# A change to a kernel

A Trainium2 kernel in raw Bass. Each change is traced through the code before it is run; then its result is given, and at the end why.

## The inputs

From the reference program:

~~~python
D_MODEL = 1024
BATCH = 1
SEQ = 256
DEPTH = 2
SC_WIDTH = D_MODEL // 2
SC_KERNEL = 3
MLA_HEADS = 8
MLA_NOPE = 64
MLA_ROPE = 32
MLA_V = 64
MLA_Q_RANK = 384
MLA_KV_RANK = 256
ROPE_BASE = 10000.0
Q_BLOCK = 128
IN_COLS = 3 * SC_WIDTH + MLA_Q_RANK + MLA_KV_RANK + MLA_ROPE
MIX_WIDTH = SC_WIDTH + MLA_HEADS * MLA_V
CONF_KERNEL = 31
CONF_WIDTH = D_MODEL
D_FF = 4 * D_MODEL
N_EVEN = (DEPTH + 1) // 2
N_ODD = DEPTH // 2
EPS = 1e-6
DEPTH_2 = 1
HEAD_DIM = 64
ROPE_THETA = 10000.0
NORM_EPS = 1e-6
NEG_INF = -1e30
DIFF_HEADS = 4
DIFF_V_DIM = 2 * HEAD_DIM
DIFF_WIDTH = DIFF_HEADS * DIFF_V_DIM
NSA_HEADS = 8
NSA_KV_GROUPS = 2
NSA_HEADS_PER_GROUP = NSA_HEADS // NSA_KV_GROUPS
NSA_WIDTH = NSA_HEADS * HEAD_DIM
KV_COLS = NSA_KV_GROUPS * HEAD_DIM
CMP_BLOCK = 32
CMP_STRIDE = 16
CMP_HIDDEN = 4 * HEAD_DIM
SLC_BLOCK = 64
SLC_TOPK = 16
WINDOW = 512
NSA_Q_BLOCK = 64
N_BRANCHES = 3
MIX_WIDTH_2 = DIFF_WIDTH + NSA_WIDTH
_drawn_inputs = setup_inputs
def setup_inputs(seed=0):
    out = dict(first_inputs(seed))
    for name, value in second_inputs(seed + 1).items():
        if name != "x":
            out[name + "_2"] = value
    return out
def setup_inputs(seed=0):
    import zlib
    import numpy as np
    out = dict(_drawn_inputs(seed))
    spreads = {}
    factors = {'even_q_norm': 8.0,
     'even_kv_norm': 7.534,
     'odd_b_pw1': 3.904,
     'odd_ln_b': 4.138,
     'lambda_q1_2': 200.0,
     'lambda_q2_2': 8.0,
     'lambda_k2_2': 8.0,
     'diff_subln_2': 3.244,
     'k_cmp_pos_2': 64.0,
     'v_cmp_pos_2': 4.585,
     'ffn_post_norm_2': 3.014,
     'lambda_k1_2': 8.0,
     'k_cmp_w1_2': 5.223,
     'k_cmp_w2_2': 5.025}
    for name, (base, spread) in spreads.items():
        noise = np.random.default_rng([zlib.crc32(name.encode()), seed]).standard_normal(out[name].shape)
        drawn = base * np.exp(spread * noise) if base else spread * noise
        out[name] = jnp.asarray(drawn.astype(out[name].dtype))
    for name, factor in factors.items():
        out[name] = (out[name] * factor).astype(out[name].dtype)
    return out
~~~

## The kernel

This version passes the check below. Parts that the changes do not touch are left out, as marked.

~~~python
from contextlib import ExitStack
import numpy as np
import concourse.bass as bass
from concourse import mybir
F32 = mybir.dt.float32
F32R = mybir.dt.float32r
BF16 = mybir.dt.bfloat16
I32 = mybir.dt.int32
ALU = mybir.AluOpType
ACT = mybir.ActivationFunctionType
AX = mybir.AxisListType.X
ds = bass.ds
P = 128
T = 256
M = T // P
D = 1024
KD = D // P
EPS = 1e-6
# ... lines 19 to 27 left out
FFT = 128
# ... lines 29 to 32 left out
HD = 64
DH = 4
LAM_INIT = 0.8 - 0.6 * float(np.exp(-0.3 * 0))
FF = 2816
FF_BLOCKS = FF // 256
# ... lines 38 to 52 left out
def shape_constants():
# ... lines 54 to 74 left out
    half = np.arange(1, FFT // 2)
# ... lines 76 to 111 left out
N_PIECES = _n
# ... lines 113 to 116 left out
    def link(self, ins):
        self.count += 1
        ins.then_inc(self.sem, 1)
        self.eng.wait_ge(self.sem, self.count if self.turn is None else self.turn * self.per + self.count)
# ... lines 121 to 126 left out
def two_blocks(nc, a, out):
    with ExitStack() as ctx:
# ... lines 129 to 131 left out
        def S(name):
            if name not in sems:
                sems[name] = ctx.enter_context(nc.semaphore(name))
            return sems[name]
# ... lines 136 to 139 left out
        act_hl = sb("act_hl", [P, KD, 2 * T], F32R)
        hl2 = sb("hl2", [P, 5, 2 * T], F32R)
        nrm = sb("nrm", [P, M, D])
        gain = [sb(f"gain{i}", [P, D]) for i in range(4)]
# ... lines 144 to 146 left out
        st = sb("st", [P, 192])
# ... lines 148 to 150 left out
        def AR(at, *dims, p=P, p0=0):
            n = int(np.prod(dims))
            v = arena[p0:p0 + p, at:at + n]
            if len(dims) == 2:
                return v.rearrange("p (a b) -> p a b", a=dims[0])
            if len(dims) == 3:
                return v.rearrange("p (a b c) -> p a b c", a=dims[0], b=dims[1])
            if len(dims) == 4:
                return v.rearrange("p (a b c d) -> p a b c d", a=dims[0], b=dims[1], c=dims[2])
            return v
# ... lines 161 to 179 left out
        taps_w = AR(4864, D, p=TAPS)
        rawb = AR(5888, 2048)
        sel_raw = AR(7936, 2, P)
        pq = AR(8192, 2, D)
        eg = AR(10240, 2, T)
        bias_pw1 = hl2[:, 0:2, :].rearrange("p a n -> p (a n)")
        bias_rest = hl2[:, 2:4, :].rearrange("p a n -> p (a n)")
        bias_pw2, bias_dw = bias_rest[:, 0:512], bias_rest[:, 512:1024]
        sel = hl2[:, 4, 0:2 * P].rearrange("p (i t) -> p i t", i=2)
# ... lines 189 to 191 left out
        nqt = [v.rearrange("p (a b d) -> p a b d", a=4, b=3) for v in (
            gain[0][:, 0:768], AR(7168, 768))]
# ... lines 194 to 202 left out
        t1, t2 = nrm[:, 0, :], nrm[:, 1, :]
        kcv = hl2[:, :, :].rearrange("p a b -> p (a b)")[:, 0:1088].rearrange("p (a i w) -> p a i w", a=2, i=2)
        vsel = nrm[:, 1, 0:512].rearrange("p (h d) -> p h d", h=8)
        pcT = nrm[:, 1, 512:768]
        pcm = nrm[:, 1, 768:1024].rearrange("p (m h n) -> p m h n", m=2, h=8)
        pc = nrm[:, 0, 0:256].rearrange("p (a h m n) -> p a h m n", a=2, h=4, m=2)
        hidrep = nrm[:, 0, 256:512].rearrange("p (c h n) -> p c h n", c=2, h=8)
        hid_kv = nrm[:, 0, 512:632]
        hidc, hidv = (hid_kv[:, 60 * i:60 * i + 60].rearrange("p (c n) -> p c n", c=2) for i in range(2))
        hid_th = nrm[:, 0, 640:760]
        hpre = nrm[0:67, 1, 512:1024].rearrange("p (a n) -> p a n", a=2)
        kcT = nrm[:, 0, 896:926]
# ... lines 215 to 217 left out
        cs1 = sb("cs1", [P, 2, M, ROPE])
        posi = sb("posi", [P, M], I32)
        lamn = sb("lamn", [P, 1])
        mask_id = sb("mask_id", [P, P], BF16)
        mask_neg = sb("mask_neg", [P, P], BF16)
        ssh = st[:, 144:148]
        ssx = st[:, 160:164]
        rs_post, rs_pre = st[:, 150:152], st[:, 152:154]
# ... lines 226 to 231 stand in the diff
        ss4, rs4 = st[:, 12:16], st[:, 16:20]
        mv = st[:, 20:24].rearrange("p (m c) -> p m c", m=2)
        bns = st[:, 24:48].rearrange("p (m h c) -> p m h c", m=2, h=2)
        ss8, rs8 = st[:, 48:56], st[:, 56:64]
        nmx = [st[:, 72 + 4 * i:76 + 4 * i] for i in range(2)]
        rsum = [st[:, 80 + 4 * i:84 + 4 * i] for i in range(2)]
        rinv = [st[:, 88 + 4 * i:92 + 4 * i] for i in range(2)]
        cf = [st[:, 96 + 4 * i:100 + 4 * i] for i in range(2)]
        lam4 = st[:, 106:110]
        cmx = st[:, 112:128]
        crs = st[:, 128:144]
# ... lines 243 to 250 left out
        ps = ctx.enter_context(nc.psum_tensor("ps", [P, 8, 512], F32))
        ACC, UP = 0, 4
        TURN_BANK = (ACC, ACC, ACC, ACC, UP, ACC)
# ... lines 254 to 266 left out
        def score_bank(u):
            return UP if u < DH else ACC + 2 - 2 * (u % 2)
# ... lines 269 to 329 left out
        with nc.Block() as block:
            @block.sync
            def _(sp):
# ... lines 333 to 340 left out
                def load_gain(s, src):
                    if s >= 4:
                        sp.wait_ge(S("gain_used"), s - 3)
                    sp.dma_start(gain[s % 4][:, :], src.partition_broadcast(P)).then_inc(S(f"gain{s % 4}"), 16)
# ... lines 345 to 347 left out
                for m in range(M):
                    sp.dma_start(x[:, m, :], a["x"][0, m * P:(m + 1) * P, :]).then_inc(S(f"x_in{m}"), 16)
# ... lines 350 to 352 left out
                def small(dst, src, sem="small"):
                    sp.dma_start(dst, src).then_inc(S(sem), 16)
# ... lines 355 to 362 left out
                sp.dma_start(posi[:, :], a["positions"][0].rearrange("(m p) -> p m", p=P),
                              allow_slow_non_contiguous=True).then_inc(S("small"), 16)
# ... lines 365 to 426 left out
                f0 = FIRST["ffn"]
                def gate_up(n, i, turn):
                    for h in range(2):
                        for g, w in enumerate((w_gate, w_up)):
                            load_in_loop(n + h, turn, 3, w[:, 4 * h:4 * h + 4, ds(i * 256, 256)], (256 * g, 256 * g + 256))
                gate_up(f0, 0, 0)
                with sp.Fori(1, FF_BLOCKS) as i:
                    gate_up(f0 - 1, i, i)
                    load_in_loop(f0 + 1, i, 3, w_down[:, ds((i - 1) * 2, 2), :])
                n = N_PIECES - 1
                sp.wait_ge(S("w_split"), n - FF_RING + 1)
                sp.dma_start(raw[slot_of(n)][:, :].rearrange("p (k n) -> p k n", k=2),
                             w_down[:, 2 * FF_BLOCKS - 2:2 * FF_BLOCKS, :]).then_inc(S(f"landed{slot_of(n)}"), 16)
# ... lines 440 to 446 left out
            def _(gp):
                me = Steps(gp, S("pool_step"))
                cursor = [0]
                def hi(n):
                    gp.wait_ge(S(f"landed{slot_of(n)}"), landed_at(n))
                    if n >= back(n):
                        gp.wait_ge(S("pe_piece"), n - back(n) + 1)
                    w = width_of(n)
                    gp.tensor_scalar(w_hi[slot_of(n)][:, 0:w], raw[slot_of(n)][:, 0:w], 1.0, 0.0,
                                     ALU.mult, ALU.add).then_inc(S("w_hi"), 1)
                def hi_until(n):
                    while cursor[0] <= min(n, N_PIECES - 1):
                        hi(cursor[0])
                        cursor[0] += 1
                def hi_in_loop(n, turn, per):
                    each = landed_at(n + per) - landed_at(n)
                    gp.wait_ge(S(f"landed{slot_of(n)}"), turn * each + landed_at(n))
                    gp.wait_ge(S("pe_piece"), turn * per + (n - back(n) + 1))
                    gp.sem_inc(S("pool_turn"), 1)
                    gp.tensor_scalar(w_hi[slot_of(n)][:, :], raw[slot_of(n)][:, :], 1.0, 0.0,
                                     ALU.mult, ALU.add).then_inc(S("w_hi"), 1)
                def rsqrt(dst, src, parts, sem):
                    for c0, c1, scale in parts:
# ... lines 470 to 476 stand in the diff
                    gp.wait_ge(S("ssq"), squares[0])
                    h = sums[:, 2 * m:2 * m + 1]
                    me.link(gp.tensor_scalar(h, h, sums[:, 2 * m + 1:2 * m + 2], eps, ALU.add, ALU.add))
                    gp.tensor_tensor(dst[:, m:m + 1], h, mhalf[:, 0:1], ALU.pow).then_inc(S("rstd"), 1)
                def next_eps(m):
                    squares[0] += 2
                    gp.wait_ge(S("ssq"), squares[0])
                    h, c = ssx[:, 2 * m:2 * m + 1], rs_pre[:, m:m + 1]
                    me.link(gp.tensor_scalar(h, h, ssx[:, 2 * m + 1:2 * m + 2], EPS, ALU.add, ALU.add))
                    me.link(gp.tensor_tensor(h, h, c, ALU.mult))
                    me.link(gp.tensor_tensor(h, h, c, ALU.mult))
                    me.link(gp.tensor_scalar(eps_next[:, m:m + 1], h, h, EPS, ALU.mult, ALU.mult))
                def bias_low(i, dst):
                    gp.wait_ge(S("bias_hi"), i + 1)
                    gp.wait_ge(S("w_hi"), cursor[0])
                    gp.tensor_tensor(dst[64:P, :], rawb[64:P, 1024 * i:1024 * i + 1024], dst[64:P, :].bitcast(F32),
                                     ALU.subtract).then_inc(S("bias_lo"), 1)
                    gp.wait_ge(S("bias_lo"), i + 1)
                def boundary(s, last):
# ... lines 496 to 498 left out
                    eps = [eps_next[:, m:m + 1] if s - 1 in SCALE_LATER else EPS for m in range(M)]
                    row_rsqrt(rs_post, ssh, 0, eps[0])
# ... lines 501 to 503 left out
                    else:
                        row_rsqrt(rs_pre, ssx, 0)
                    gp.wait_ge(S("normed"), all_normed - 2)
                    if s == 4:
                        hi_until(last + 3)
                        row_rsqrt(rs_post, ssh, 1, eps[1])
                        hi_until(last + 4)
                        row_rsqrt(rs_pre, ssx, 1)
                    else:
                        hi_until(last + 2)
                        row_rsqrt(rs_post, ssh, 1, eps[1])
                        if s in SCALE_LATER:
                            next_eps(1)
                        else:
# ... lines 518 to 526 stand in the diff
                rsqrt(rs4, ss4, [(0, 2, 1.0 / QR), (2, 4, 1.0 / KVR)], S("lat_rstd"))
                def mlp(n0, s):
                    hi_until(n0 + 3)
                    if s == 0:
                        gp.memset(rawb, 0.0).then_inc(S("bias_zero"), 1)
                    with gp.Fori(0, MLP_BLOCKS - 1) as i:
                        for j in range(4):
                            hi_in_loop(n0 + 4 + j, i, 4)
                    cursor[0] = n0 + 4 * MLP_BLOCKS
                    boundary(2 * s + 2, n0 + 4 * MLP_BLOCKS - 1)
                gp.wait_ge(S("w_hi"), cursor[0])
# ... lines 538 to 541 left out
                for m in range(M):
                    gp.wait_ge(S("ln_stats"), m + 1)
                    me.link(gp.tensor_scalar(ss[:, m:m + 1], mv[:, m, 1:2], EPS, None, ALU.add))
                    gp.tensor_tensor(rstd[:, m:m + 1], ss[:, m:m + 1], mhalf[:, 0:1], ALU.pow)\
# ... lines 546 to 548 left out
                gp.wait_ge(S("diff_ssq"), 1)
                rsqrt(rs8, ss8, [(0, 8, 1.0 / P)], S("diff_rstd"))
                cursor[0] = FIRST["w_out_2"] + 4
                gp.wait_ge(S("w_hi"), cursor[0])
                f0 = FIRST["ffn"]
                boundary(5, f0 - 1)
                with gp.Fori(0, FF_BLOCKS - 2) as i:
                    for j in range(3):
                        q = f0 + 3 + j
                        base = landed_at(q)
                        each = 32 if (q - f0 - 2) % 3 < 2 else 16
                        gp.wait_ge(S(f"landed{slot_of(q)}"), i * each + base)
                        gp.wait_ge(S("pe_piece"), i * 3 + (q - FF_RING + 1))
                        gp.sem_inc(S("pool_turn"), 1)
                        gp.tensor_scalar(w_hi[slot_of(q)][:, :], raw[slot_of(q)][:, :], 1.0, 0.0,
                                         ALU.mult, ALU.add).then_inc(S("w_hi"), 1)
                cursor[0] = f0 + 3 * (FF_BLOCKS - 1)
                hi_until(N_PIECES)
                row_rsqrt(rs_post, ssh, 0)
                row_rsqrt(rs_post, ssh, 1)
            @block.vector
            def _(dve):
                me = Steps(dve, S("dve_step"))
                link = me.link
                tt, stt, tsc = dve.tensor_tensor, dve.scalar_tensor_tensor, dve.tensor_scalar
# ... lines 574 to 595 left out
                def piece_done(n, turn=0, per=0):
                    dve.wait_ge(S("pe_piece"), turn * per + n + 1)
                def act_lo(src, k0, n, count, scale=1.0):
# ... lines 599 to 602 left out
                    else:
                        stt(dst, src, scale, high, ALU.mult, ALU.subtract).then_inc(S("act_lo"), 1)
                norms, rsts, outs, ssqs = [0], [0], [0], [0]
                his = [0]
                def next_rstd():
                    rsts[0] += 1
                    dve.wait_ge(S("rstd"), rsts[0])
                half = (slice(0, 512), slice(512, D))
                def gain_half(m, h):
                    return tt(nrm[:, m, half[h]], tall_out(ACC, m)[:, half[h]], gain[norms[0] % 4][:, half[h]], ALU.mult)
                def post_gain(m, h=None):
                    if m == 0:
                        g = norms[0]
                        dve.wait_ge(S("tile_out"), outs[0] + 1)
                        dve.wait_ge(S(f"gain{g % 4}"), 16 * (g // 4 + 1))
                        outs[0] += 1
                        gain_half(0, 1).then_inc(S("gained"), 1)
                        dve.wait_ge(S("ssq"), ssqs[0] + 1)
                        link(gain_half(0, 0))
                    else:
                        dve.wait_ge(S("ssq"), ssqs[0] + h + 1)
# ... lines 624 to 629 left out
                def pre_tile(m, g):
                    next_rstd()
                    ssqs[0] += 4 if g else 2
                    if m == 0:
                        dve.wait_ge(S(f"gain{g % 4}"), 16 * (g // 4 + 1))
                    for h in half:
                        stt(nrm[:, m, h], x[:, m, h], rs_pre[:, m:m + 1], gain[g % 4][:, h], ALU.mult, ALU.mult)\
                            .then_inc(S("normed"), 1)
                def post_add_pre(s, m, g):
                    next_rstd()
                    ssqs[0] += 4
                    if m == 0:
                        dve.wait_ge(S(f"gain{g % 4}"), 16 * (g // 4 + 1))
                    for i, h in enumerate(half):
                        stt(x[:, m, h], nrm[:, m, h], rs_post[:, m:m + 1], x[:, m, h], ALU.mult, ALU.add)\
                            .then_inc(S("x_new"), 1)
                        dve.wait_ge(S("x_new"), 4 * (s - 1) + 2 * m + i + 1)
                        stt(nrm[:, m, h], x[:, m, h], rs_pre[:, m:m + 1], gain[g % 4][:, h], ALU.mult, ALU.mult)\
                            .then_inc(S("normed"), 1)
                def low_tile(m, bank):
                    n = TILE_STEP[m]
                    for k0 in range(0, KD, n):
                        his[0] += 1
                        dve.wait_ge(S("act_hi"), his[0])
                        k = slice(k0, k0 + n)
                        tt(act_hl[:, k, T + m * P:T + (m + 1) * P], turned_part(bank, m, k0, n),
                           act_hl[:, k, m * P:(m + 1) * P].bitcast(F32), ALU.subtract).then_inc(S("act_lo"), 1)
                def boundary(s, last):
# ... lines 658 to 662 left out
                    else:
                        post_add(0)
                        pre_tile(0, g + 1)
                    post_gain(1, 0)
                    low_tile(0, TURN_BANK[s])
# ... lines 668 to 672 left out
                    else:
# ... lines 674 to 678 left out
                        pre_tile(1, g + 1)
                    low_tile(1, TURN_BANK[s])
                    if s in SCALE_LATER:
                        lo_half(last + 2, 0)
                    if s != 4:
                        lo_half(last + 2, 1)
                    norms[0] += 2
                    dve.sem_inc(S("gain_used"), 2)
                def rope(dst, src, cos, sin, ta, tb, half):
                    idx = (slice(None),) * (len(dst.shape) - 1)
                    first, second = idx + (slice(0, half),), idx + (slice(half, 2 * half),)
                    link(tt(ta, src, cos, ALU.mult))
# ... lines 691 to 702 stand in the diff
                dve.tensor_copy(col[:, 0, 0:VROWS], ps[:, ACC + 3, 0:VROWS]).then_inc(S("cols_read"), 1)
                dve.wait_ge(S("cols_read"), 1)
                lo_until(3)
                dve.wait_ge(S("small"), 16 * 12)
                posf, ang = rt[:, 0, 0:2], rt[:, 1:2, 0:32].rearrange("p o (m f) -> p (o m) f", m=2)
                link(dve.tensor_copy(posf, posi[:, :]))
                for m in range(M):
                    link(tsc(ang[:, m, :], cst[:, C_FREQ:C_FREQ + 16], posf[:, m:m + 1], None, ALU.mult))
                for i, quarter in enumerate((0.25, 0.0)):
                    turns = rt[:, 2 + i:3 + i, 0:32].rearrange("p o (m f) -> p (o m) f", m=2)
                    red = rt[:, 4 + i:5 + i, 0:32].rearrange("p o (m f) -> p (o m) f", m=2)
                    link(tsc(turns, ang, 1.0 / (2 * float(np.pi)), quarter, ALU.mult, ALU.add))
                    link(tsc(turns, turns, ROUND, -ROUND, ALU.add, ALU.add))
                    link(stt(red, turns, -TWO_PI[0], ang, ALU.mult, ALU.add))
                    link(stt(red, turns, -TWO_PI[1], red, ALU.mult, ALU.add))
                    link(stt(red, turns, -TWO_PI[2], red, ALU.mult, ALU.add))
                    link(tsc(red, red, float(np.pi) / 2 if i == 0 else 0.0, 3.1415925, ALU.add, ALU.min))
# ... lines 720 to 724 left out
                link(stt(rt[:, 6:8, :].rearrange("p a b -> p (a b)"), bc[:, 768:832], 1.0, bc[:, 832:896],
                         ALU.mult, ALU.mult, accum_out=lam4[:, 0:1]))
                stt(rt[:, 6:8, :].rearrange("p a b -> p (a b)"), bc[:, 896:960], 1.0, bc[:, 960:1024],
                    ALU.mult, ALU.mult, accum_out=lam4[:, 1:2]).then_inc(S("lam_sums"), 1)
                dve.wait_ge(S("lam_exp"), 1)
                link(tt(lamn[:, :], lam4[:, 3:4], lam4[:, 2:3], ALU.subtract))
                link(tsc(lamn[:, :], lamn[:, :], -LAM_INIT, None, ALU.add))
                link(dve.tensor_copy(mask_id[:, :], ident))
                dve.tensor_copy(mask_neg[:, :], causal).then_inc(S("mask"), 1)
                link(dve.memset(cx[:, :, 0:1], 0.0))
                link(dve.memset(cx[:, :, T + 1:T + 2], 0.0))
                def wide_sum(b, dst):
                    for j in range(2):
                        dve.wait_ge(S("half_copied"), 2 * b + j + 1)
                        c = slice(2 * j, 2 * j + 2)
                        ins = tt(dst[:, c, :], ps[:, UP + 2 * j:UP + 2 * j + 2, 0:T], ctmp[:, c, :], ALU.add)
# ... lines 741 to 744 left out
                for m in range(M):
                    stt(lat[:, m, 0:QR], ps[:, ACC + 2 * m, 0:QR], rs4[:, m:m + 1], bc[:, 0:QR], ALU.mult, ALU.mult)
                    stt(lat[:, m, QR:QR + KVR], ps[:, ACC + 2 * m + 1, 0:KVR], rs4[:, 2 + m:3 + m],
# ... lines 748 to 755 left out
                for i, (k, n) in enumerate(((0, 2), (2, 2), (4, 1))):
# ... lines 757 to 802 left out
                for j in range(4):
                    dve.wait_ge(S("k_turned"), j + 1)
                    dve.tensor_copy(kT1[0:QKD, 2 * j:2 * j + 2, :],
                                    ps[0:QKD, UP + j, :].rearrange("p (h t) -> p h t", h=2)).then_inc(S("kT"), 1)
# ... lines 807 to 893 left out
                for h in half:
                    for m in range(M):
                        dve.wait_ge(S("ln_rstd"), m + 1)
                        tsc(nrm[:, m, h], tall_out(ACC, m)[:, h], mv[:, m, 0:1], rstd[:, m:m + 1], ALU.subtract, ALU.mult)\
                            .then_inc(S("normed"), 1)
                lo_until(FIRST["pw2"] + 3)
                for j in range(4):
                    dve.wait_ge(S("z_tanh"), j + 1)
                    c = slice(2 * j, 2 * j + 2)
                    stt(zb[:, c, :], eb[:, c, :], 1.0, zb[:, c, :], ALU.add, ALU.mult).then_inc(S("silu"), 1)
# ... lines 904 to 1038 left out
                for t in range(DH + 2, HEADS + 2):
# ... lines 1040 to 1043 left out
                    if t == DH + 2:
# ... lines 1045 to 1048 left out
                        dve.tensor_copy(pcT, ps[:, UP + 3, 0:256]).then_inc(S("pcT"), 1)
# ... lines 1050 to 1052 left out
                    if t == DH + 3:
                        dve.tensor_reduce(ss8, sq, AX, ALU.add).then_inc(S("diff_ssq"), 1)
# ... lines 1055 to 1073 left out
                f0 = FIRST["ffn"]
                def silu_gate(i):
                    for j in range(2):
                        dve.wait_ge(S("ff_half"), 2 * i + j + 1)
                        dst = (gsum, usum)[j]
                        tt(dst, ps[:, UP + 2 * j:UP + 2 * j + 2, 0:T], htmp[:, 2 * j:2 * j + 2, :], ALU.add)\
                            .then_inc(S("ff_sum"), 1)
                    dve.wait_ge(S("ff_tanh"), i + 1)
                    link(stt(gsum, esum, 1.0, gsum, ALU.add, ALU.mult))
                    tt(hb[:, 0:2, :], gsum, usum, ALU.mult).then_inc(S("ff_hidden"), 1)
                def ff_lo(i, dst=hl2):
                    dve.wait_ge(S("ff_hi"), i + 1)
                    stt(dst[:, 0:2, T:2 * T], hb[:, 0:2, :], 0.5, dst[:, 0:2, 0:T].bitcast(F32), ALU.mult, ALU.subtract)\
                        .then_inc(S("ff_lo"), 1)
                lo_until(f0 + 2)
                silu_gate(0)
                lo_until(f0 + 3)
                ff_lo(0)
                with dve.Fori(0, FF_BLOCKS - 2) as i:
                    me.enter(i, 1)
                    lo(f0 + 4, i, 3)
                    lo(f0 + 5, i, 3)
                    silu_gate(i + 1)
                    lo(f0 + 6, i, 3)
                    ff_lo(i + 1)
                me.leave(FF_BLOCKS - 2)
                cursor[0] = f0 + 4 + 3 * (FF_BLOCKS - 2)
                lo_until(N_PIECES - 1)
                silu_gate(FF_BLOCKS - 1)
                ff_lo(FF_BLOCKS - 1, act_hl)
                post_gain(0)
                post_add(0)
                ssqs[0] += 2
                post_gain(1, 0)
                post_gain(1, 1)
                post_add(1)
            @block.scalar
            def _(act):
                me = Steps(act, S("act_step"))
                link = me.link
                f = act.activation
# ... lines 1115 to 1122 stand in the diff
                def act_high(src, k0, n, scale=1.0):
                    f(act_hl[:, k0:k0 + n, 0:T], src, ACT.Copy, scale=scale).then_inc(S("act_hi"), 1)
                turns, outs = [0], [0]
                def hi(n):
                    act.wait_ge(S(f"landed{slot_of(n)}"), landed_at(n))
                    act.wait_ge(S("pe_piece"), n - back(n) + 1)
                    act.wait_ge(S("w_hi"), n)
                    w = width_of(n)
                    f(w_hi[slot_of(n)][:, 0:w], raw[slot_of(n)][:, 0:w], ACT.Copy).then_inc(S("w_hi"), 1)
                def square(m, src, total, at=0):
                    f(junk[:, m, at:at + src.shape[1]], src, ACT.Square, scale=1.0 / D ** 0.5, accum_out=total)\
                        .then_inc(S("ssq"), 1)
                def post_square(m, h, last):
                    if m == 0 and h == 0:
                        outs[0] += 1
                        act.wait_ge(S("tile_out"), outs[0])
                    elif m == 0:
                        act.wait_ge(S("gained"), outs[0])
                    elif h == 0:
                        act.wait_ge(S("half_out"), outs[0])
# ... lines 1143 to 1145 left out
                def x_square(m, h):
                    square(m, x[:, m, 512 * h:512 * h + 512], ssx[:, 2 * m + h:2 * m + h + 1], 512 * h)
                def high_tile(m, bank):
                    n = TILE_STEP[m]
                    for k0 in range(0, KD, n):
                        turns[0] += 1
                        act.wait_ge(S("turned"), turns[0])
                        f(act_hl[:, k0:k0 + n, m * P:(m + 1) * P], turned_part(bank, m, k0, n), ACT.Copy)\
                            .then_inc(S("act_hi"), 1)
                def boundary(s, last):
                    post_square(0, 0, last)
                    post_square(0, 1, last)
                    for h in range(2):
                        act.wait_ge(S("x_new"), 4 * (s - 1) + h + 1)
                        x_square(0, h)
# ... lines 1161 to 1165 left out
                    for h in range(2):
                        act.wait_ge(S("x_new"), 4 * (s - 1) + h + 3)
                        x_square(1, h)
                    if s not in SCALE_LATER:
                        high_tile(1, TURN_BANK[s])
                    if s != 4:
                        for n in range(last + 3, min(last + 4, FIRST["ffn"] + 2) + 1):
                            hi(n)
                def high_of_turned(bank, pairs):
                    for j in range(pairs):
                        turns[0] += 1
                        act.wait_ge(S("turned"), turns[0])
# ... lines 1178 to 1185 stand in the diff
                hi(c)
                hi(c + 1)
                for i in range(2):
                    act.wait_ge(S("angles"), i + 1)
                    red = rt[:, 4 + i:5 + i, 0:32].rearrange("p o (m f) -> p (o m) f", m=2)
                    f(cs1[:, i, :, 16 * i:16 * i + 16], red, ACT.Sin).then_inc(S("sines"), 1)
                act.wait_ge(S("lam_sums"), 1)
                act.wait_ge(S("dve_step"), 1)
                f(lam4[:, 2:4], lam4[:, 0:2], ACT.Exp).then_inc(S("lam_exp"), 1)
                def wide_half(b):
                    piece_done(W_IN_WIDE[b] + 1)
                    for j in range(2):
                        if b:
                            act.wait_ge(S("wide_read"), 2 * b - 1 + j)
                        f(ctmp[:, 2 * j:2 * j + 2, :], ps[:, UP + 2 * j:UP + 2 * j + 2, T:2 * T], ACT.Copy)\
# ... lines 1201 to 1204 left out
                for c0, c1, i in ((0, QR, 0), (QR, QR + KVR, 2)):
                    for m in range(M):
                        f(lat[:, m, c0:c1], ps[:, ACC + 2 * m + i // 2, 0:c1 - c0], ACT.Square, accum_out=ss4[:, i + m:i + m + 1])\
# ... lines 1208 to 1211 left out
                for i, (k, n) in enumerate(((0, 2), (2, 2), (4, 1))):
                    act.wait_ge(S("lat_turned"), i + 1)
                    f(hl2[:, k:k + n, 0:T], turned(ACC, k, n), ACT.Copy).then_inc(S("lat_hi"), 1)
# ... lines 1215 to 1225 left out
                for m in range(M):
                    src = tall_out(UP, m).rearrange("p (h d) -> p h d", h=NH)
                    f(kf[:, m, :, 0:NOPE], src[:, :, 0:NOPE], ACT.Copy)
                    f(v1[:, m, :, :], src[:, :, NOPE:NOPE + VD], ACT.Copy).then_inc(S("kv_nope"), 1)
                for j in range(4):
                    act.wait_ge(S("q_turned"), j + 1)
                    f(qT[0:QKD, 2 * j:2 * j + 2, :], ps[0:QKD, ACC + j, :].rearrange("p (h t) -> p h t", h=2),
                      ACT.Copy, scale=float(QKD) ** -0.5).then_inc(S("qT"), 1)
# ... lines 1234 to 1242 left out
                for h in range(NH):
# ... lines 1244 to 1247 left out
                    for m in range(M):
                        ins = f(prob[h % 3][:, m, :], ps[:, b, m * T:(m + 1) * T], ACT.Exp, bias=nmx[b][:, m:m + 1],
                                accum_out=rsum[b][:, m:m + 1])
# ... lines 1251 to 1303 left out
                for b in range(4):
                    piece_done(FIRST["pw1"] + 2 * b + 1)
                    for m in range(M):
                        if b:
                            act.wait_ge(S("u"), 2 * b - 1 + m)
                        f(eg[:, m, :], ps[:, PW_BANKS[b][m], T:2 * T], ACT.Tanh, scale=0.5).then_inc(S("gate_tanh"), 1)
# ... lines 1310 to 1314 left out
                for k in range(KD):
# ... lines 1316 to 1318 left out
                    if k % 2:
# ... lines 1320 to 1322 left out
                        f(eb[:, k - 1:k + 1, :], zb[:, k - 1:k + 1, :], ACT.Tanh, scale=0.5).then_inc(S("z_tanh"), 1)
# ... lines 1324 to 1357 left out
                for j in range(4):
                    act.wait_ge(S("dqk_turned"), j + 1)
                    f(dqkT[:, 2 * j:2 * j + 2, :], ps[:, UP + j, :].rearrange("p (h t) -> p h t", h=2), ACT.Copy,
                      scale=HD ** -0.5 if j < 2 else 1.0).then_inc(S("dqkT"), 1)
# ... lines 1362 to 1365 left out
                def queries_turned(swap):
                    for j in range(2):
                        act.wait_ge(S("nq_turned"), 2 * swap + j + 1)
                        f((nqT, nqT_swap)[swap][:, 2 * j:2 * j + 2, :], ps[:, ACC + 2 + j, :].rearrange("p (h t) -> p h t", h=2), ACT.Copy,
                          scale=HD ** -0.5).then_inc(S("nqT"), 1)
                def diff_out(u):
                    act.wait_ge(S("att_out"), u + 1)
                    for m in range(M):
                        ins = f(od[:, 2 * u + m, :], ps[:, UP + 3, m * P:(m + 1) * P], ACT.Copy,
                                scale=rinv[u % 2][:, 2 * m:2 * m + 1])
                    ins.then_inc(S("od"), 1)
                HEADS = DH + NH
                def exponentials(u):
# ... lines 1379 to 1382 left out
                    for m, c in enumerate((slice(0, 128), slice(128, 384))):
                        for j in range(2):
                            k = 2 * m + j
                            ins = f(p2[b][:, j, c], ps[:, bank + j, c], ACT.Exp, bias=nmx[b][:, k:k + 1],
                                    accum_out=rsum[b][:, k:k + 1])
                    ins.then_inc(S("att_exp"), 1)
                def probs_turned(u):
# ... lines 1390 to 1394 left out
                    if u < DH:
                        f(pt2[u % 2][:, 0, :], ps[:, UP + 2, 0:384], ACT.Copy).then_inc(S("att_pT"), 1)
# ... lines 1397 to 1414 left out
                f(hid_th, ps[:, ACC + 1, 0:120], ACT.Tanh, scale=0.5).then_inc(S("hid_tanh"), 1)
# ... lines 1416 to 1437 left out
                f0 = FIRST["ffn"]
                def gate_half(i, turn):
# ... lines 1440 to 1451 left out
                    f(esum, gsum, ACT.Tanh, scale=0.5).then_inc(S("ff_tanh"), 1)
                def ff_hi(i, dst=hl2):
                    act.wait_ge(S("ff_hidden"), i + 1)
                    f(dst[:, 0:2, 0:T], hb[:, 0:2, :], ACT.Copy, scale=0.5).then_inc(S("ff_hi"), 1)
# ... lines 1456 to 1467 left out
            def _(pe):
                def mm(o, l, r, start, stop):
                    return pe.matmul(o, l, r, start=start, stop=stop, skip_group_check=True)
                def turn(o, src):
                    return pe.transpose(o, src, ident[0:src.shape[0], 0:src.shape[0]])
                def keep_warm(bank, n):
                    for _ in range(n):
                        mm(ps[:, bank, :], mask_id[:, :], mask_neg[:, :].unsqueeze(1).to_broadcast([P, 4, P]), True, True)
# ... lines 1476 to 1481 left out
                def wide(n, bank, lhs_k0, moving, first, last, k, cols, turn_=0, per=0, read=None, out=False):
# ... lines 1483 to 1502 left out
                    ins.then_inc(S("pe_piece"), 1)
                def tall(n, bank, lhs, lhs_k0, first, last, k, cols, turn_=0, per=0, tiles=range(M), free=True, half=None, apart=2, split=512, low_last=False):
                    if low_last:
                        pe.wait_ge(S("w_hi"), n + 1)
                    else:
                        arrived(n, turn_, per)
                    wh = w_hi[slot_of(n)][:, 0:k * cols].rearrange("p (k n) -> p k n", k=k)
                    wl = w_lo[slot_of(n)][:, 0:k * cols].rearrange("p (k n) -> p k n", k=k)
                    for parts in ((0, 2), (1,)) if low_last else ((0, 1, 2),):
                        if parts == (1,):
                            arrived(n, turn_, per)
                        for kk in range(k):
                            for m in tiles:
                                h = lhs[:, lhs_k0 + kk, m * P:(m + 1) * P]
                                l = lhs[:, lhs_k0 + kk, T + m * P:T + (m + 1) * P]
                                for part in parts:
                                    lt, w = ((h, wh), (h, wl), (l, wh))[part]
                                    for j, c0 in enumerate(range(0, cols, split)):
                                        if half is not None and j != half:
                                            continue
                                        c1 = min(cols, c0 + split)
                                        ins = mm(ps[:, bank + apart * m + j, 0:c1 - c0], lt, w[:, kk, c0:c1],
                                                 first and kk == 0 and part == 0, last and kk == k - 1 and part == 2)
                    if free:
                        ins.then_inc(S("pe_piece"), 1)
                    return ins
                def tall_by_tile(n, lhs, first=False, waits=None, turn_bank=None):
                    for j, (src, k0) in enumerate(lhs):
                        if waits and waits[j]:
                            pe.wait_ge(S(waits[j][0]), waits[j][1])
                        ins = tall(n + j, ACC, src, k0, first and j == 0, j == len(lhs) - 1, 2, 1024, tiles=(0,), free=False)
                    ins.then_inc(S("tile_out"), 1)
                    for h in range(2):
                        for j, (src, k0) in enumerate(lhs):
                            if h == 1 and j == len(lhs) - 1 and turn_bank is not None:
                                turn_m(turn_bank, 0)
                            ins = tall(n + j, ACC, src, k0, first and j == 0, j == len(lhs) - 1, 2, 1024, tiles=(1,),
                                       free=h == 1, half=h)
                        if h == 0:
                            ins.then_inc(S("half_out"), 1)
                normed, lows = [0], [0]
                def turn_m(bank, m):
                    for k in range(KD):
                        if k % 4 == 0:
                            normed[0] += 1
                            pe.wait_ge(S("normed"), normed[0])
                        ins = turn(turned_tile(bank, m, k // 4)[:, k % 4, :], nrm[:, m, k * P:(k + 1) * P])
# ... lines 1550 to 1553 left out
                def wide_by_tile(n, turn_bank, between=None, out=False, turn_late=True):
                    def by_tile(v, m):
                        return v.rearrange("p (a t) -> p a t", a=2)[:, :, m * P:(m + 1) * P]
                    def low_part(piece_, toks, cs):
                        h, wl = piece_ - n, pv_hl(w_lo, piece_)
                        for c in cs:
                            for kk in range(4):
                                ins = mm(ps[:, UP + c, toks], wl[:, kk, c * P:(c + 1) * P],
                                         act_hl[:, 4 * h + kk, toks], False, h == 1 and kk == 3)
                        return ins
                    for m in range(M):
                        if m == 1 and turn_late:
                            turn_m(turn_bank, 1)
                            keep_warm(turn_bank, 4)
                        for h in range(2):
                            pe.wait_ge(S("w_hi"), n + h + 1)
                            wh = pv_hl(w_hi, n + h)
                            for kk in range(4):
                                tile_lows(m, 4 * h + kk)
                                for c in range(4):
                                    ins = mm(by_tile(ps[:, UP + c, :], m), wh[:, kk, c * P:(c + 1) * P],
                                             by_tile(act_hl[:, 4 * h + kk, :], m), m == 0 and h == 0 and kk == 0, False)
# ... lines 1576 to 1583 left out
                    for c in range(4):
                        low_part(n, slice(P, T), (c,))
                        ins = low_part(n + 1, slice(0, T), (c,))
                        if c == 3:
                            ins.then_inc(S("pe_piece"), 2)
                        if out and c == 1:
                            ins.then_inc(S("front_out"), 1)
                def turn_normed(bank=ACC):
                    for k in range(KD):
                        for m in range(M):
                            if k == 0:
                                keep_warm(SPEC + 1, 10 if m == 0 else 4)
                            pe.wait_ge(S("normed"), normed[0] + 2 * (k // 4) + m + 1)
                            ins = turn(turned(bank, k, 1)[:, 0, m * P:(m + 1) * P], nrm[:, m, k * P:(k + 1) * P])
                        if k % 2:
                            ins.then_inc(S("turned"), 1)
# ... lines 1600 to 1607 stand in the diff
                wide_by_tile(W_IN_WIDE[0], ACC, turn_rows, turn_late=False)
                lows[0] += TILE_LOWS
                pe.wait_ge(S("cols_read"), 1)
                for j, (k, kn) in enumerate(TALL_K):
                    tall(FIRST["w_in_tall"] + j, ACC, act_hl, k, j == 0, j == 2, kn, A_COLS, split=QR)
                for b in (1, 2):
                    for h in range(2):
                        wide(W_IN_WIDE[b] + h, UP, 4 * h, act_hl, h == 0, h == 1, 4, 512,
                             read=("wide_read", 2 * b - 1, 2 * b) if h == 0 else None)
                    if b == 1:
                        pe.wait_ge(S("kpe"), 1)
                        for i, (k, kn) in enumerate(((0, 2), (2, 2), (4, 1))):
# ... lines 1620 to 1625 left out
                for j, (k, kn) in enumerate(UQ_K):
                    if j == 0:
                        pe.wait_ge(S("lat_lo"), 3)
                    tall(FIRST["w_uq"] + j, ACC, hl2, k, j == 0, j == 1, kn, NH * QKD)
                pe.wait_ge(S("wide_read"), 6)
                tall(FIRST["w_ukv"], UP, hl2, 3, True, True, 2, 1024)
# ... lines 1632 to 1639 left out
                for h in range(NH):
                    for m in range(M):
                        ins = turn(ps[0:QKD, UP + h // 2, (h % 2) * T + m * P:(h % 2) * T + (m + 1) * P], kf[:, m, h, :])
# ... lines 1643 to 1645 left out
                def probs_times_v(p):
# ... lines 1647 to 1651 left out
                    for k in range(M):
                        for j in range(2):
                            h = 2 * p + j
                            ins = mm(ps[64 * j:64 * j + 64, 4 + p % 2, 0:T], v1[:, k, h, :], probT[h % 4][:, k, :],
# ... lines 1656 to 1690 left out
                def mlp(n0, s):
# ... lines 1692 to 1694 left out
                    def up(n, i, per, turn_=None):
                        free = ("hidden", 2 * blocks + 2 * i + 1, 2 * blocks + 2 * i + 2)
# ... lines 1697 to 1731 left out
                def pw(b, h):
# ... lines 1733 to 1736 left out
                    ins.then_inc(S("pe_piece"), 1)
# ... lines 1738 to 1780 left out
                pw_part(n, 0, 1, PW_BANKS[0][1], (2,)).then_inc(S("pe_piece"), 1)
# ... lines 1782 to 1784 left out
                ins.then_inc(S("pe_piece"), 1)
# ... lines 1786 to 1848 left out
                def compress(q):
# ... lines 1850 to 1860 left out
                    ins.then_inc(S("pe_piece"), 1)
# ... lines 1862 to 1955 left out
                def compressed_kv():
                    pe.wait_ge(S("hidc"), 1)
                    pe.wait_ge(S("small"), 16 * 12)
# ... lines 1959 to 2002 left out
                keep_warm(ACC, 8)
# ... lines 2004 to 2008 left out
                keep_warm(UP + 2, 4)
                scores_of(DH + 2)
                turn_of(DH)
                for t in range(DH + 2, DH + NH + 1):
                    if t + 1 < DH + NH:
                        scores_of(t + 1)
                    if t == DH + 2:
                        turn_of(t - 1)
                        keep_warm(UP + 2, 4)
# ... lines 2018 to 2031 left out
                tall(FIRST["w_out_2"], ACC, act_hl, 0, True, False, 2, 1024)
                out_of_pair(NH // 2 - 1)
                lows[0] += 6
                tall_by_tile(FIRST["w_out_2"] + 1, [(act_hl, 2), (act_hl, 4), (act_hl, 6)],
                             waits=[None, None, ("act_lo", lows[0])], turn_bank=TURN_BANK[5])
                f0 = FIRST["ffn"]
                def gate_up(n, i, per):
                    free = ("ff_sum", 2 * i + 1, 2 * i + 2)
                    for h in range(2):
                        wide(n + h, UP, 4 * h, act_hl, h == 0, h == 1, 4, 512, i, per,
                             read=free if h == 0 else None, out=h == 1)
                wide_by_tile(f0, ACC, out=True)
# ... lines 2044 to 2055 stand in the diff
    from concourse import mybir as _mybir
    from concourse.bass_utils import run_bass_kernel_spmd as _run
    nc = _bacc.Bacc("TRN2", target_bir_lowering=False, num_devices=1)
    arrays = {name: _np.ascontiguousarray(v) for name, v in inputs.items()}
    arrays["shape_constants"] = shape_constants()
    aps = {name: nc.dram_tensor(f"in_{name}", v.shape, _mybir.dt.from_np(v.dtype), kind="ExternalInput").ap()
           for name, v in arrays.items()}
    result = nc.dram_tensor("result", (1, T, D), _mybir.dt.float32, kind="ExternalOutput").ap()
    two_blocks(nc, aps, result)
    r = _run(nc, [{f"in_{name}": v for name, v in arrays.items()}], core_ids=[0])
    return r.results[0]["result"]
~~~

## The check

Each version is built for the chip and then run in the instruction-level simulator with its race detector on. The run must end, and the outputs must be finite and agree with the reference within bounds. A version can fail by a data race, a semaphore race, a deadlock, NaN or inf, wrong values, a read of memory that it has not written, or a refusal by the build. The simulator fills memory that was never written with NaN and refuses most reads of bytes that still belong to an earlier tile.

## Change 1, to the kernel above

~~~diff
--- before.py
+++ after.py
@@ -226,6 +226,7 @@
         eps_next = st[:, 168:170]
         SCALE_LATER = (1, 3)
         junk = AR(0, M, D)
+        one_row = AR(2048, P, p=1)
         ss = st[:, 0:2]
         rstd = st[:, 2:4]
         mhalf = st[:, 4:12]
@@ -470,7 +471,10 @@
                         me.link(gp.tensor_scalar(src[:, c0:c1], src[:, c0:c1], scale, EPS, ALU.mult, ALU.add))
                     n = parts[-1][1]
                     gp.tensor_tensor(dst[:, 0:n], src[:, 0:n], mhalf[:, 0:n], ALU.pow).then_inc(sem, 1)
+                gp.memset(mask_id[:, :], 0.0)
+                gp.memset(mask_neg[:, :], 0.0).then_inc(S("blank"), 1)
                 me.link(gp.memset(mhalf, -0.5))
+                gp.memset(one_row, 1.0).then_inc(S("one_row"), 1)
                 squares = [0]
                 def row_rsqrt(dst, sums, m, eps=EPS):
                     squares[0] += 2
@@ -518,9 +522,15 @@
                             row_rsqrt(rs_pre, ssx, 1)
                         cursor[0] = min(last + 4, FIRST["ffn"] + 2) + 1
                         gp.wait_ge(S("w_hi"), cursor[0])
-                row_rsqrt(rs_pre, ssx, 0)
+                def first_rsqrt(m):
+                    gp.wait_ge(S("first_sq"), m + 1)
+                    gp.wait_ge(S("second_sq"), m + 1)
+                    h = ssx[:, 2 * m:2 * m + 1]
+                    me.link(gp.tensor_scalar(h, h, ssx[:, 2 * m + 1:2 * m + 2], EPS, ALU.add, ALU.add))
+                    gp.tensor_tensor(rs_pre[:, m:m + 1], h, mhalf[:, 0:1], ALU.pow).then_inc(S("rstd"), 1)
+                first_rsqrt(0)
                 hi_until(0)
-                row_rsqrt(rs_pre, ssx, 1)
+                first_rsqrt(1)
                 hi_until(FIRST["w_in_tall"] + 2)
                 cursor[0] = FIRST["mlp0"]
                 gp.wait_ge(S("lat_ssq"), 4)
@@ -691,12 +701,24 @@
                     link(tt(tb[first], src[second], sin[first], ALU.mult))
                     link(tt(tb[second], src[first], sin[second], ALU.mult))
                     return tt(dst, ta, tb, ALU.add)
-                pre_tile(0, 0)
+                def first_square(m):
+                    dve.wait_ge(S(f"x_in{m}"), 16)
+                    stt(junk[:, m, 512:D], x[:, m, 512:D], 1.0 / D, x[:, m, 512:D], ALU.mult, ALU.mult,
+                        accum_out=ssx[:, 2 * m + 1:2 * m + 2]).then_inc(S("second_sq"), 1)
+                def first_norm(m):
+                    next_rstd()
+                    for i, h in enumerate(half):
+                        dve.wait_ge(S("gain_row"), i + 1)
+                        stt(nrm[:, m, h], x[:, m, h], rs_pre[:, m:m + 1], ps[:, ACC + 2 + i, :], ALU.mult, ALU.mult)\
+                            .then_inc(S("normed"), 1)
+                first_square(0)
+                first_norm(0)
+                first_square(1)
                 low_tile(0, ACC)
+                first_norm(1)
                 lo_until(0)
-                pre_tile(1, 0)
+                low_tile(1, ACC)
                 lo_until(1)
-                low_tile(1, ACC)
                 norms[0] = 1
                 dve.sem_inc(S("gain_used"), 1)
                 dve.wait_ge(S("cols"), 1)
@@ -1115,8 +1137,9 @@
                 def small(dst, src, sem="small"):
                     act.dma_start(dst, src).then_inc(S(sem), 16)
                 small(cst[:, 0:P], a["shape_constants"][:, 0:P], "cst_in")
-                act.wait_ge(S("x_in0"), 16)
-                small(gain[0][:, :], a["sandwich_gains"][0, 0, :].partition_broadcast(P), "gain0")
+                small(gain[0][0:1, :], a["sandwich_gains"][0, 0:1, :], "gain0")
+                act.wait_ge(S("pool_step"), 1)
+                f(st[:, 171:172], mhalf[:, 0:1], ACT.Square)
                 his = [0]
                 def piece_done(n, turn=0, per=0):
                     act.wait_ge(S("pe_piece"), turn * per + n + 1)
@@ -1178,8 +1201,8 @@
                         act_high(turned(bank, 2 * j, 2), 2 * j, 2)
                 for m in range(M):
                     act.wait_ge(S(f"x_in{m}"), 16)
-                    for h in range(2):
-                        x_square(m, h)
+                    f(junk[:, m, 0:512], x[:, m, 0:512], ACT.Square, scale=1.0 / D ** 0.5, accum_out=ssx[:, 2 * m:2 * m + 1])\
+                        .then_inc(S("first_sq"), 1)
                 for m in range(M):
                     high_tile(m, ACC)
                 c = FIRST["w_in_conv"]
@@ -1600,8 +1623,17 @@
                     normed[0] += 4
                 def need_lows(n):
                     pe.wait_ge(S("act_lo"), n)
+                pe.wait_ge(S("blank"), 1)
+                keep_warm(UP + 3, 10)
+                pe.wait_ge(S("one_row"), 1)
+                pe.wait_ge(S("gain0"), 16)
+                for h in range(2):
+                    mm(ps[:, ACC + 2 + h, :], one_row, gain[0][0:1, 512 * h:512 * h + 512], True, True)\
+                        .then_inc(S("gain_row"), 1)
+                keep_warm(UP + 3, 6)
                 pe.wait_ge(S("cst_in"), 16)
                 turn_m(ACC, 0)
+                keep_warm(UP + 3, 4)
                 def turn_rows():
                     pe.wait_ge(S("rows_in"), 16 * 5)
                     turn(ps[:, ACC + 3, 0:VROWS], rows[0:VROWS, 0, :]).then_inc(S("cols"), 1)
@@ -2044,12 +2076,23 @@
                 gate_up(f0 + 2, 0, 0)
                 pe.wait_ge(S("ff_lo"), 1)
                 tall(f0 + 4, ACC, hl2, 0, True, False, 2, 1024)
-                with pe.Fori(1, FF_BLOCKS - 1) as i:
+                with pe.Fori(1, FF_BLOCKS - 2) as i:
                     gate_up(f0 + 2, i, 3)
                     pe.wait_ge(S("ff_lo"), i + 1)
                     tall(f0 + 4, ACC, hl2, 0, False, False, 2, 1024, i, 3)
+                gate_up(f0 + 2, FF_BLOCKS - 2, 3)
+                pe.wait_ge(S("ff_lo"), FF_BLOCKS - 1)
+                def ninth(m, half=None):
+                    return tall(N_PIECES - 2, ACC, hl2, 0, False, False, 2, 1024, tiles=(m,), free=False, half=half)
+                def tenth(m, half=None):
+                    return tall(N_PIECES - 1, ACC, act_hl, 0, False, True, 2, 1024, tiles=(m,), free=False, half=half)
+                ninth(0)
+                ninth(1, 0)
                 pe.wait_ge(S("ff_lo"), FF_BLOCKS)
-                tall_by_tile(N_PIECES - 1, [(act_hl, 0)])
+                tenth(0).then_inc(S("tile_out"), 1)
+                tenth(1, 0).then_inc(S("half_out"), 1)
+                ninth(1, 1).then_inc(S("pe_piece"), 1)
+                tenth(1, 1).then_inc(S("pe_piece"), 1)
 def kernel(**inputs):
     import numpy as _np
     import concourse.bacc as _bacc
~~~

### Trace

1. Hunks in order.
 - `one_row = AR(2048, P, p=1)`: arena columns 2048 to 2175, partition 0.
 - Pool start: memsets of `mask_id` and `mask_neg` (`blank`), and of `one_row` (semaphore `one_row`).
 - Pool: `first_rsqrt` replaces the two opening `row_rsqrt` calls; it waits on `first_sq` and `second_sq`.
 - VectorE: `first_square` and `first_norm` replace `pre_tile`; the low tiles and `lo_until` are reordered.
 - ScalarE: `gain0` loads one row; a `Square` goes into `st[:, 171:172]`; the opening squares cover half rows and raise `first_sq`.
 - TensorE: `keep_warm` on UP+3, and two matmuls into ACC+2 and ACC+3 (`gain_row`).
 - TensorE tail: the loop loses its last trip, and the last two down pieces are interleaved.

2. Masks. Does TensorE read `mask_id` before it is written? `gp.memset(mask_neg[:, :], 0.0).then_inc(S("blank"), 1)` follows the `mask_id` memset. Each Q7 core starts the second instruction after finishing its share of the first, and completion needs all eight cores (the Trainium skill, GPSIMD Engine Reference), so `blank` at 1 covers both. VectorE later overwrites the masks with `link(dve.tensor_copy(mask_id[:, :], ident))`. That copy stands after its `cols` wait. `cols` is raised in `turn_rows`, after all 20 new warming matmuls; matmuls complete in program order, so those reads are finished. Closed.

3. Gain broadcast. `one_row` is [1, 128] and `gain[0][0:1, ...]` is [1, 512], both from partition 0. Contraction 1 gives a [128, 512] output, one bank each. TensorE waits `one_row` at 1 and `gain0` at 16, so both operands are written. The product is 1.0 times the gain, with start true. Only row 0 of `gain[0]` is filled now: who reads rows 1 to 127? The only consumer of that first gain was `pre_tile(m, 0)`, and it is gone; `norms[0] = 1` sends the next use to `gain[1]`.

4. Reuse of `gain[0]`. Load s = 4 waits `gain_used` at 1. VectorE raises that after both `first_norm` calls, each of which waited `gain_row` at 1 and 2. TensorE's reads therefore precede the overwrite, and the later increments of `gain0` follow its first 16. Closed.

5. Banks ACC+2 and ACC+3. Does a transpose overwrite the gains before tile 1 is normalised? In `tall_by_tile`, `turn_m(turn_bank, 0)` runs while tile 1 still accumulates at `bank + apart * m + j`, which is ACC+2 and ACC+3. Tile 0 transposes must thus sit in ACC and ACC+1, leaving tile 1 the other two. Transposes of tile 0 wait `normed` 1 and 2; those of tile 1 wait 3 and 4. At 3, VectorE has finished reading ACC+2 and may be reading ACC+3, while TensorE writes only ACC+2. At 4, ACC+3 is read too. No bank collision. `turn_rows` writes ACC+3, and its place in `wide_by_tile` is left out.

6. UP+3 receives warming zeros. `wide_by_tile` starts each bank UP+c with start true at m = 0, h = 0, kk = 0, clearing the bank's bits, so tile 0 overwrites and tile 1's columns overwrite on first write. Nothing of the zeros is summed.

7. Opening sums. ScalarE puts half 0 in `ssx` column 2m with scale 1/sqrt(D) squared; VectorE puts half 1 in column 2m+1 with `1.0 / D`. Pool waits `first_sq` and `second_sq` at m+1, then adds both and EPS and raises to -0.5. The values match the old form. The operand from PSUM in `first_norm` is the only tensor input from there; x is in SBUF and `rs_pre` is a pointer scalar, so it is legal.

8. Counts. The old opening raised `ssq` four times. Pool's `squares` counted 2 + 2 and VectorE's `ssqs` 2 + 2. Now `ssq` is 0, `squares` stays 0 and `ssqs` stays 0, since `first_norm` adds nothing. At the first boundary Pool waits 2 and VectorE waits 1: consistent. `rstd` still rises twice and `next_rstd` is called twice.

9. `junk` halves: ScalarE writes columns 0 to 511 of a tile and VectorE 512 to 1023, disjoint. Later ScalarE writes follow through `second_sq`, `rstd` and `normed`. Column 171 of `st` meets no printed range (`eps_next` ends at 169); its source `mhalf` is complete once `pool_step` is 1, raised by the linked memset.

10. `one_row` against other arena users: the printed opening users are `junk` (0 to 2047) and later regions from 4864. The remaining arena views are left out, so an overlap with an early load cannot be decided.

11. Reordered VectorE. Can `low_tile(1, ACC)` before `lo_until(1)` close a cycle? It needs ScalarE's `act_hi`, which needs TensorE's tile 1 transposes. TensorE's high parts of tile 0 need `w_hi` 1 and 2, which Pool gives after `first_rsqrt(1)`; that needs `second_sq` at 2, raised before `low_tile(0, ACC)`. The final loop does `low_part(n, slice(P, T), ...)` and `low_part(n + 1, slice(0, T), ...)`. Only piece n's low for tokens 0 to 127 is left for the middle, and `lo_until(0)` precedes `low_tile(1)`. The exact middle lines are left out. No cycle appears.

12. Pool's `hi_until(0)` between the two rsqrts needs only piece 0 to land, so `first_norm(1)` gets its value. Closed.

13. Tail indices with FF_BLOCKS = 11. The loop now runs i = 1 to 8. Then `gate_up(f0 + 2, 9, 3)` takes pieces f0+29 and f0+30, the same as old trip 9. Down 9 is f0+4+27 = f0+31, and the last down piece is f0+32 = N_PIECES-1, so `ninth` on N_PIECES-2 is right. `ff_lo` at 10 covers block 9 and at 11 covers block 10.

14. Tail cycle. `ninth(0)` and `ninth(1, 0)` raise no `pe_piece` before the wait for `ff_lo` 11. Does block 10 need that count? Block 10's gate pieces bring `pe_piece` to f0+31, enough for `piece_done(f0+30)`. VectorE's `ff_lo(FF_BLOCKS - 1, act_hl)` writes `act_hl`, not `hl2`, so it need not wait for down 9. Weights of the last piece need the slot FF_RING back. The loop is one 3-piece trip and its slots repeat, so a ring of at least three frees piece f0+29 or earlier, already counted. ScalarE's last `ff_hi` lines are left out.

15. Tail sums. Tile 0 gets ninth then tenth whole; tile 1 half 0 gets both; half 1 gets both after `half_out`. Each (tile, half) takes each piece once, with start false. `pe_piece` rises twice, ending as before. ScalarE reads ACC and ACC+1 after `tile_out` and ACC+2 after `half_out`, while TensorE writes ACC+3. No collision, and `hl2` has no later writer.

16. Weighing: no printed line yields a fault. The riskiest new access is VectorE's reading of ACC+2 and ACC+3 beside the tile 1 transposes, closed by `pe.wait_ge(S("normed"), normed[0])`. Remaining doubt lies in the hidden arena map and ScalarE's last block. The forecast is a pass.

Verdict before the run: it passes the check (chance of passing: 82 in 100).

### Result

The version passed the check. It also gave the right result on a Trainium2 chip.

## Why change 1 passed

A near version failed with a semaphore race:

~~~text
SemaphoreRace: Activation (I-1899) increments semaphore 121:ssq from 2 to 3 and is not ordered after Pool (I-391)'s wait for it >= 2, which can be met by DVE (I-736) (incremented it to 1) and also by this update: on hardware the wait may pass after either.
~~~

From that version to this one:

~~~diff
--- before.py
+++ after.py
@@ -523,7 +523,13 @@
                         cursor[0] = min(last + 4, FIRST["ffn"] + 2) + 1
                         gp.wait_ge(S("w_hi"), cursor[0])
-                row_rsqrt(rs_pre, ssx, 0)
+                def first_rsqrt(m):
+                    gp.wait_ge(S("first_sq"), m + 1)
+                    gp.wait_ge(S("second_sq"), m + 1)
+                    h = ssx[:, 2 * m:2 * m + 1]
+                    me.link(gp.tensor_scalar(h, h, ssx[:, 2 * m + 1:2 * m + 2], EPS, ALU.add, ALU.add))
+                    gp.tensor_tensor(rs_pre[:, m:m + 1], h, mhalf[:, 0:1], ALU.pow).then_inc(S("rstd"), 1)
+                first_rsqrt(0)
                 hi_until(0)
-                row_rsqrt(rs_pre, ssx, 1)
+                first_rsqrt(1)
                 hi_until(FIRST["w_in_tall"] + 2)
                 cursor[0] = FIRST["mlp0"]
@@ -699,8 +705,7 @@
                     dve.wait_ge(S(f"x_in{m}"), 16)
                     stt(junk[:, m, 512:D], x[:, m, 512:D], 1.0 / D, x[:, m, 512:D], ALU.mult, ALU.mult,
-                        accum_out=ssx[:, 2 * m + 1:2 * m + 2]).then_inc(S("ssq"), 1)
+                        accum_out=ssx[:, 2 * m + 1:2 * m + 2]).then_inc(S("second_sq"), 1)
                 def first_norm(m):
                     next_rstd()
-                    ssqs[0] += 2
                     for i, h in enumerate(half):
                         dve.wait_ge(S("gain_row"), i + 1)
@@ -1197,5 +1202,6 @@
                 for m in range(M):
                     act.wait_ge(S(f"x_in{m}"), 16)
-                    x_square(m, 0)
+                    f(junk[:, m, 0:512], x[:, m, 0:512], ACT.Square, scale=1.0 / D ** 0.5, accum_out=ssx[:, 2 * m:2 * m + 1])\
+                        .then_inc(S("first_sq"), 1)
                 for m in range(M):
                     high_tile(m, ACC)
~~~

The place most easily broken was the opening sum of squares, now split between two engines: ScalarE sums columns 0 to 511 of each tile and VectorE columns 512 to 1023. The passing version gives each engine its own counter. ScalarE raises `first_sq`, VectorE raises `second_sq`, and Pool waits for both:

`gp.wait_ge(S("first_sq"), m + 1)`
`gp.wait_ge(S("second_sq"), m + 1)`

Each semaphore then has one incrementing engine, so the value m + 1 can only mean that this engine has finished tile m's half.

The near version raised one `ssq` from both engines (`x_square(m, 0)` on ScalarE, `.then_inc(S("ssq"), 1)` on VectorE) and Pool waited through `row_rsqrt` for 2. The message names that pair: an Activation increment of `ssq` from 2 to 3 is not ordered after Pool's wait for 2, which a DVE increment or that Activation update can meet. ScalarE can finish its half of tile 1 before VectorE finishes its half of tile 0; then 2 is reached with a half of tile 0 missing, and Pool would sum an unfinished column of `ssx`.

The deciding rule, that a wait must not be satisfiable by different unordered increments, comes from the message. In the original kernel ScalarE alone raised `ssq` here, in its own order.

The trace in hindsight. Step 7 decided it, with step 8 for the counts: it found both waits and matching values, though it did not say why two semaphores are needed rather than one, and step 16 named the gain banks as the riskiest access instead.

Step 14's count holds: "a ring of at least three frees piece f0+29 or earlier". The last piece is f0+32, so a ring of three frees exactly f0+29, and a larger ring an earlier piece. Step 11 has one false clause: it says Pool gives `w_hi` 1 and 2 after `first_rsqrt(1)`, but `hi_until(0)` gives the first of them before `first_rsqrt(1)`, and only the second comes after it. The conclusion of step 11 is not affected, since `second_sq` at 2 is still raised before `low_tile(0, ACC)`.

Steps 5, 10, 11 and 14 rested partly on left-out lines: the bank of `turned_tile`, the arena map, the middle of `wide_by_tile`, the last `ff_hi`. The simulator pass and the right chip result settle those doubts for the runs made.

To carry over. When work that one engine counted on a semaphore is split between two engines, check whether increments from either can meet the same wait early; a counter per engine, with a wait on each, removes that.
